# A change to a kernel

A Trainium2 kernel in raw Bass. Each change is traced through the code before it is run; then its result is given, and at the end why.

## The inputs

From the reference program:

~~~python
D_MODEL = 1024
BATCH = 1
SEQ = 256
DEPTH = 2
DEC_BATCH = 8
DEC_SEQ = 4
PAST_LEN = 2048
PAGE_SIZE = 128
A_WIDTH = D_MODEL
A_GROUPS = 8
A_GROUP_DIM = A_WIDTH // A_GROUPS
A_CHUNK = 128
R_HEADS = 4
R_QK_DIM = D_MODEL // R_HEADS
R_V_DIM = 2 * R_QK_DIM
R_QK_WIDTH = R_HEADS * R_QK_DIM
R_V_WIDTH = R_HEADS * R_V_DIM
R_CHUNK = 128
ROPE_BASE = 10000.0
IN_COLS = 2 * A_WIDTH + 2 * R_QK_WIDTH + 2 * R_V_WIDTH + 2 * D_MODEL
N_GROUPS = 4
EXPERTS_PER_GROUP = 8
N_EXPERTS = N_GROUPS * EXPERTS_PER_GROUP
TOP_K = 2
EXPERT_DIM = 256
EPS = 1e-6
kernel_name = "hybrid_gmlp_retention_hmoe_decode_step"
_drawn_inputs = setup_inputs
def setup_inputs(seed: int = 0) -> dict:
    key = jax.random.key(seed)
    ks = jax.random.split(key, 24)
    nrm = jax.random.normal
    D = D_MODEL
    f32 = jnp.float32
    return {
        "x_prompt": nrm(ks[0], (BATCH, SEQ, D), f32),
        "x_sample": nrm(ks[1], (DEC_BATCH, DEC_SEQ, D), f32),
        "state_ret": 0.05 * nrm(ks[2], (DEPTH, DEC_BATCH, R_HEADS, R_QK_DIM, R_V_DIM), f32),
        "c_prompt": nrm(ks[3], (BATCH, D), f32),
        "c_sample": nrm(ks[4], (DEC_BATCH, D), f32),
        "w_mod": 0.5 * D ** -0.5 * nrm(ks[5], (DEPTH, D, 6 * D), f32),
        "b_mod": 0.02 * nrm(ks[6], (DEPTH, 6 * D), f32),
        "norm1_g": 1.0 + 0.02 * nrm(ks[7], (DEPTH, D), f32),
        "w_in": D ** -0.5 * nrm(ks[8], (DEPTH, D, IN_COLS), f32),
        "ln_v_g": 1.0 + 0.02 * nrm(ks[9], (DEPTH, A_WIDTH), f32),
        "ln_v_b": 0.02 * nrm(ks[10], (DEPTH, A_WIDTH), f32),
        "w_s": A_CHUNK ** -0.5 * nrm(ks[11], (DEPTH, A_GROUPS, A_CHUNK, A_CHUNK), f32),
        "b_s": 1.0 + 0.02 * nrm(ks[12], (DEPTH, A_GROUPS, A_CHUNK), f32),
        "w_a_out": A_WIDTH ** -0.5 * nrm(ks[13], (DEPTH, A_WIDTH, D), f32),
        "w_b_out": R_V_WIDTH ** -0.5 * nrm(ks[14], (DEPTH, R_V_WIDTH, D), f32),
        "w_o": D ** -0.5 * nrm(ks[15], (DEPTH, D, D), f32),
        "norm2_g": 1.0 + 0.02 * nrm(ks[16], (DEPTH, D), f32),
        "w_router_group": D ** -0.5 * nrm(ks[17], (DEPTH, D, N_GROUPS), f32),
        "b_router_group": 0.01 * nrm(ks[18], (DEPTH, N_GROUPS), f32),
        "w_router_expert": D ** -0.5 * nrm(ks[19], (DEPTH, D, N_EXPERTS), f32),
        "b_router_expert": 0.01 * nrm(ks[20], (DEPTH, N_EXPERTS), f32),
        "w_gate": D ** -0.5 * nrm(ks[21], (DEPTH, N_EXPERTS, D, EXPERT_DIM), f32),
        "w_up": D ** -0.5 * nrm(ks[22], (DEPTH, N_EXPERTS, D, EXPERT_DIM), f32),
        "w_down": EXPERT_DIM ** -0.5 * nrm(ks[23], (DEPTH, N_EXPERTS, EXPERT_DIM, D), f32),
        "final_g": 1.0 + 0.02 * nrm(jax.random.fold_in(key, 99), (D,), f32),
    }
def setup_inputs(seed=0):
    import zlib
    import numpy as np
    out = dict(_drawn_inputs(seed))
    spreads = {}
    factors = {'ln_v_g': 2.761,
     'ln_v_b': 2.86,
     'b_s': 7.474,
     'norm2_g': 3.329,
     'b_router_group': 8.0,
     'b_router_expert': 6.963,
     'final_g': 2.856}
    for name, (base, spread) in spreads.items():
        noise = np.random.default_rng([zlib.crc32(name.encode()), seed]).standard_normal(out[name].shape)
        drawn = base * np.exp(spread * noise) if base else spread * noise
        out[name] = __import__('jax').numpy.asarray(drawn.astype(out[name].dtype))
    for name, factor in factors.items():
        out[name] = (out[name] * factor).astype(out[name].dtype)
    return out
~~~

## The kernel

This version passes the check below. Parts that the changes do not touch are left out, as marked.

~~~python
import math
from contextlib import ExitStack
import numpy as np
import concourse.bass as bass
from concourse import mybir
D = 1024
SEQ = 256
DEPTH = 2
NB, NT = 8, 4
NS = NB * NT
TOK = SEQ + NS
PAST = 2048
P = 128
KT = D // P
HEADS, DK, DV = 4, 256, 512
QKW, VW = HEADS * DK, HEADS * DV
GROUPS, PER_GROUP, FE = 4, 8, 256
NE = GROUPS * PER_GROUP
# ... lines 19 to 24 left out
PACK = 2 * TOK
HEAD = TOK + CAP
TAIL = PACK - HEAD
HGW = PACK + OCAP
# ... lines 29 to 31 left out
SLOT_STEPS = (
    [("mod", i) for i in range(MODS)] + [(kind, i) for kind in ("v", "u", "ga", "a", "q", "k") for i in range(2)]
    + [("vr", i) for i in range(4)] + [("gr", i) for i in range(4)] + [("st", i) for i in range(NB)]
    + [("gb", 0), ("gb", 1)] + [("b", i) for i in range(4)] + [("o", 0), ("o", 1)]
# ... lines 36 to 41 left out
def layer_steps(l):
    early = [("mod", (0, i)) for i in range(4)] + [("fold", "start"), ("scale", 1), ("affine", 1)] if l == 0 else [("affine", 1)]
    begin = [("rstd", 1)] + early
# ... lines 45 to 50 left out
    columns = [(kind, i) for kind in ("q", "k") for i in range(2)] + [("vr", i) for i in range(4)]
    spread = []
    for n, step in enumerate(columns):
        spread += [step] + late[n:n + 1]
        if n == min(len(late), len(columns) - 1):
            spread += [("fold", "token"), ("scale", 2)]
# ... lines 57 to 64 stand in the diff
    ahead = [("mod", (1, i)) for i in range(4)] if l == 0 else [("mod", (1, 10)), ("mod", (1, 11)), ("busy", 8), ("busy", 6)]
    group = ("fold", "next" if l == 0 else "gate")
    route = (
        [("ssq", 2), ("o", 0), ("o", 1), ahead[0], ("rstd", 2), ahead[1], ("busy", 6), ("affine", 2), ("logits", 0), ("htok", 0)]
        + [ahead[2]] + ([("busy", 3)] if l == 0 else []) + [("place", 0), ahead[3], ("gather", 0), ("offsets", 0), group]
# ... lines 70 to 83 left out
def tiles_of(step, l):
    kind, i = step
    if kind in ("v", "vr", "gr"):
        return ["p0", "p1", "s"]
    if kind in ("u", "ga", "a", "q", "k", "gb", "o"):
        return ["c0", "c1", "c2", "c3"]
    if kind == "mod":
        return ["modp"]
    if kind == "b":
        return ["c0", "c1"]
# ... lines 94 to 109 stand in the diff
    return ["t"]
TILES, used = {}, [0] * 8
def use(key, b):
    TILES[key] = (b, used[b])
    used[b] += 1
# ... lines 115 to 121 left out
for _l in range(DEPTH):
    if _l == 0:
        use((0, "ss1"), YBANK)
    for _s in STEPS[_l]:
        if _s[0] == "ssq":
            use((_l, "ss2"), YBANK)
        if _s == ("st", 0):
# ... lines 129 to 132 left out
        if _s[0] == "mod" or _s[0] == "fold" and waiting is not None and FOLD_OF[waiting[1][1]][0:2] == (_l, _s[1]):
            use_fold(YBANK if _s in (("fold", "next"), ("fold", "gate")) else None)
# ... lines 135 to 150 left out
for _l in range(DEPTH):
    for _s in STEPS[_l]:
        kind, i = _s
# ... lines 154 to 156 left out
        elif _s in SLOT_OF:
            LOADS.append((_l, _s))
            if kind != "st":
                LAST_TILE[_l, _s] = (_l, _s, tiles_of(_s, _l)[-1])
    for _p in range(PAIRS):
        for _q in range(3):
            LOADS.append((_l, ("pair", _p, _q)))
            LAST_TILE[_l, ("pair", _p, _q)] = (_l, ("pair", _p), "gu" if _q < 2 else "y1")
# ... lines 165 to 173 left out
for _key in LOADS:
    if _key[1][0] == "st":
# ... lines 176 to 179 left out
    l, step = key
# ... lines 181 to 183 left out
    if step[0] == "pair":
        return l * LAYER_SLOTS + TOKEN_SLOTS + 3 * step[1] + step[2]
    return l * LAYER_SLOTS + SLOT_OF[step]
CONSTS = {}
_at = 0
# ... lines 189 to 196 stand in the diff
    CONSTS[_name] = (_at, _width)
    _at += _width
CW = _at
CFIRST = P + ROWS + 1
PFIRST = 6 * KT + 2 * KT
PARAMS = {}
_at = 0
for _name, _width in [
    ("bmod", 6 * KT), ("g1", KT), ("g2", KT), ("lng", D), ("lnb", D), ("lngs", 2 * P), ("lnbs", 2 * P),
    ("bs", 8 * P), ("wst", 8 * P), ("bss", 8 * NS), ("wss", 2 * NS), ("wr", KT * 36), ("br", 1),
# ... lines 207 to 209 left out
PW = _at
def decay(head):
    return math.log1p(-(2.0 ** (-5 - head)))
def constants():
    f = np.float32
    c = np.zeros((P, CW), f)
    def put(name, value):
        at, width = CONSTS[name]
        c[:, at:at + width] = np.asarray(value, f).reshape(P, width)
    p = np.arange(P)
    put("ident", np.eye(P))
    put("modfold", (p[:, None] % NS == np.arange(ROWS)[None, :]))
    put("tri", p[:, None] < p[None, :])
    put("tri_copies", p[:, None] < p[None, :] % NS)
    put("tri_incl", p[:, None] <= p[None, :])
    put("fold", (p[:, None] % NS == p[None, :] % NS) * 0.25)
    half = DK // 2
    inv_freq = np.power(f(10000.0), -np.arange(half, dtype=f) / f(half)).astype(f)
    pos = np.concatenate([np.arange(SEQ), np.tile(PAST + np.arange(NT), NB)]).astype(f)
    angle = (inv_freq[:, None] * pos[None, :]).astype(f)
    put("cos", np.cos(angle))
    put("sin", np.sin(angle))
    g = np.array([decay(h) for h in range(HEADS)])
# ... lines 233 to 240 stand in the diff
    h, b, s = p // NS, p % NS // NT, p % NT
    same = (h[:, None] == h[None, :]) & (b[:, None] == b[None, :]) & (s[None, :] >= s[:, None])
# ... lines 243 to 248 stand in the diff
    put("iota8", np.broadcast_to(np.arange(8) - 64, (P, 8)))
    e = np.arange(NE)
    put("iota32", np.broadcast_to(e - 576, (P, NE)))
    put("base32", np.broadcast_to(e * CAP, (P, NE)))
    put("slotcol", p)
    put("eps", np.full(P, EPS))
    put("half", np.full(P, -0.5))
    put("novr", np.broadcast_to(np.arange(NOVER), (P, NOVER)))
    put("gurow", np.broadcast_to(TOKEN_SLOTS + e // 2 * 3 + e % 2, (P, NE)))
    put("drow", np.broadcast_to(TOKEN_SLOTS + e // 2 * 3 + 2, (P, NE)))
    put("dhalf", np.broadcast_to(e % 2, (P, NE)))
    return c
QK_AT = 0
MERGED_AT = QK_AT + 2 * KT * TOK
VV_AT = MERGED_AT + KT * TOK
SG_AT = VV_AT + 2 * VW + DV
WORK = SG_AT + 2 * VW + DV
TURNS = 6
SUM_BANKS = (6, 7, 2, 3, 4, 5)
VARS = 3 + 2 * HEADS + 1
LN_DONE = 3
B_DONE = 2 * HEADS + 1
NORMS = 2 * DEPTH
SAMPLES = slice(SEQ, TOK)
TTILES = ((0, P), (1, P), (2, NS))
def build(nc, stream, consts, params, x_in, c_in, gfin, y_out, state_out, state_sample_out, v_out):
    f32, i32 = mybir.dt.float32, mybir.dt.int32
    ALU, ACT, AX = mybir.AluOpType, mybir.ActivationFunctionType, mybir.AxisListType
    with ExitStack() as ctx:
        def sb(name, shape, dt=f32):
            return ctx.enter_context(nc.sbuf_tensor(name, shape, dt))
        def sem(name):
            return ctx.enter_context(nc.semaphore(name))
        ring = [sb(f"ring{r}", [P, SLOT]) for r in range(RING)]
        cst = sb("cst", [P, CW])
        prm = sb("prm", [P, PW])
        xT = sb("xT", [P, KT, TOK])
        hT = sb("hT", [P, KT, TOK])
        cT = sb("cT", [P, KT, 32])
        mods = sb("mods", [P, DEPTH, 6 * KT, ROWS])
        bias_next = sb("bias_next", [P, 6 * KT])
        scaled = sb("scaled", [P, KT, ROWS])
        modp = sb("modp", [P, 2, 512])
        ones = sb("ones", [P, P])
        spare = sb("spare", [P, 1])
        work = sb("work", [P, WORK])
        rope = sb("rope", [P, 2, TOK])
        stats = sb("stats", [P, 2, 6])
# ... lines 297 to 304 stand in the diff
        novf = sb("novf", [1, 2])
        novi = sb("novi", [1, 2], i32)
        otab = sb("otab", [1, 4, NOVER], i32)
        offi = sb("offi", [1, NE], i32)
        gfs = sb("gfs", [P, KT])
        ovd = sb("ovd", [P, KT * TOK])
        slotcol = sb("slotcol_now", [P, 1])
        ps = [ctx.enter_context(nc.psum_tensor(f"ps{b}", [P, 512], f32)) for b in range(8)]
        def C(name):
            at, width = CONSTS[name]
            return cst[:, at:at + width]
        def R(name):
            at, width = PARAMS[name]
            return prm[:, at:at + width]
        def cut(ap, *shape):
            if len(shape) == 1:
                return ap
            names = "abc"[:len(shape)]
            return ap.rearrange(f"p ({' '.join(names)}) -> p {' '.join(names)}", **dict(zip(names, shape)))
        def W(at, *shape):
            return cut(work[:, at:at + int(np.prod(shape))], *shape)
        qT = W(QK_AT, KT, TOK)
        kT = W(QK_AT + KT * TOK, KT, TOK)
        bT = W(QK_AT, 2 * KT, TOK)
        merged = W(MERGED_AT, KT, TOK)
        vn = W(VV_AT, 2, D)
        vns = W(VV_AT + 2 * D, 2, P)
        uT = W(VV_AT + 2 * D + 2 * P, KT, TOK)
        vr = W(VV_AT, 2, VW)
        vrs = W(VV_AT + 2 * VW, DV)
        sgb = cut(ovd[:, :], KT, TOK)
        sg = W(SG_AT, 2, VW)
        sgs = W(SG_AT + 2 * VW, DV)
        mixed = W(SG_AT, 512)
# ... lines 339 to 345 stand in the diff
            place[0] += int(np.prod(shape))
            return W(at, *shape)
        xs = [W(0, KT, P)]
        ovw = work[:, KT * P:KT * P + SLOT]
        psel = X(3, PACK)
        htok = X(3, D)
# ... lines 352 to 360 left out
        yslot = X(D)
        first_xs = cut(yslot, KT, P)
        part = X(TOK)
        diag = cut(prm[:, bs_at:bs_at + 3 * 4 * P], 3 * 4, P)
        over_hid = cut(ovd[:, 2 * D:2 * D + 4 * 64], 4, 64)
# ... lines 366 to 394 left out
        var_ready = sem("var_ready")
        rstd_ready = sem("rstd_ready")
        ln_ready = sem("ln_ready")
        fold_ready = sem("fold_ready")
        v_stored = sem("v_stored")
# ... lines 400 to 406 stand in the diff
        x_ready = sem("x_ready")
        exp_in = sem("exp_in")
        exp_out = sem("exp_out")
        counts_ready = sem("counts_ready")
        offsets_ready = sem("offsets_ready")
# ... lines 412 to 428 left out
        def wait_reads(eng, keys, free=None):
            least = {}
            for key in keys:
                b, u = TILES[key]
                least[b] = max(least.get(b, 0), u + 1)
            if free is not None:
                b, u = TILES[free]
                least[b] = max(least.get(b, 0), u)
            for b, value in least.items():
                if value > 0:
                    eng.wait_ge(acc_free[b], value)
        def wait_free(pe, key, reads=()):
            wait_reads(pe, reads, free=key)
            return ps[bank(key)]
        def wait_made(eng, key):
            b, u = TILES[key]
            eng.wait_ge(acc_ready[b], u + 1)
            return ps[b]
        def made(ins, key):
            ins.then_inc(acc_ready[bank(key)], 1)
        def taken(ins, key):
            ins.then_inc(acc_free[bank(key)], 1)
# ... lines 451 to 454 left out
        def tiles(l, step, names):
            return [(l, step, name) for name in names]
        def mod_of(l):
            return mods[:, l, :, :]
        def row(ap, index):
            return ap[bass.ds(index, 1), :, :].rearrange("o p w -> (o p) w")
        block = ctx.enter_context(nc.Block())
        @block.sync
        def _(sp):
            def load(n):
                sp.dma_start(ring[n % RING][:, :], row(stream, row_of(LOADS[n]))).then_inc(slot_loaded[n % RING], 16)
            def load_half(n, half):
                cols = slice(half * SLOT // 2, (half + 1) * SLOT // 2)
                landed = rest_of_slot if half else slot_loaded
                sp.dma_start(ring[n % RING][:, cols], row(stream, row_of(LOADS[n]))[:, cols]).then_inc(landed[n % RING], 16)
            sp.dma_start(cT[:, :, :], c_in).then_inc(c_loaded, 16)
            sp.dma_start(xT[:, :, :], x_in).then_inc(x_loaded, 16)
            sp.dma_start(prm[:, 0:PFIRST], params[0, :, 0:PFIRST]).then_inc(head_loaded, 16)
# ... lines 473 to 476 left out
            for n in range(RING, len(LOADS)):
                if n == RING + 1:
                    sp.dma_start(cst[:, CFIRST:CW], consts[:, CFIRST:CW]).then_inc(rest_loaded, 16)
                    sp.dma_start(gfs[:, :], gfin).then_inc(rest_loaded, 16)
                    sp.dma_start(prm[:, PFIRST:PW], params[0, :, PFIRST:PW]).then_inc(params_loaded[0], 16)
# ... lines 482 to 499 left out
            sp.wait_ge(rf_stored, 16 * HEADS * DEPTH)
        @block.gpsimd
        def _(pool):
# ... lines 503 to 505 left out
            def inverse_root(l, n):
# ... lines 507 to 512 left out
                pool.tensor_tensor(rstd[:, m:m + 1], rstd[:, m:m + 1], C("half"), ALU.pow).then_inc(rstd_ready, 1)
            for l in range(DEPTH):
                if l > 0:
                    pool.wait_ge(x_ready, (norm_of(l, 1) - 1) * KT + 1)
                    pool.dma_start(prm[:, PFIRST:PW], params[l, :, PFIRST:PW]).then_inc(params_loaded[l], 16)
                pool.wait_ge(params_loaded[l], 16)
                wss = cut(R("wss"), 2, NS)
                mask = C("mixmask").rearrange("p (o t) -> p o t", o=1).broadcast_to([P, 2, NS])
                pool.tensor_tensor(wss, wss, mask, ALU.mult).then_inc(mask_ready, 1)
# ... lines 522 to 525 left out
                for step in STEPS[l]:
# ... lines 527 to 531 left out
                    elif step == ("lnfold", 1):
# ... lines 533 to 535 left out
                        pool.dma_start(row(v_out, l), work[:, VV_AT + 2 * D:VV_AT + 2 * D + 2 * P]).then_inc(v_stored, 16)
                        pool.memset(prm[:, ln_at:ln_at + 2 * D], 0.0).then_inc(qm_zero, 1)
                    elif kind == "st":
                        if i == 0:
                            wait_reads(pool, [(l, ("kts", 0), "t")])
                        for b in range(2) if i == 0 else range(i + 1, min(i + 2, NB)):
                            if b >= 2:
                                wait_made(pool, (l, ("st", b - 2), f"1{HEADS - 1}"))
                            pool.tensor_tensor(kzm[:, b % 2, :], kzs[:, :], C("zetas")[:, b:b + 1].broadcast_to([P, DK]), ALU.mult).then_inc(kzm_ready, 1)
# ... lines 545 to 561 left out
                if l + 1 < DEPTH:
                    pool.dma_start(prm[:, 0:PFIRST], params[l + 1, :, 0:PFIRST]).then_inc(head_next, 16)
                first = pool.value_load(novi[0:1, 0:1], min_val=0, max_val=DEPTH * NOVER)
                number = pool.value_load(novi[0:1, 1:2], min_val=0, max_val=NOVER)
                with pool.If(number > 0):
                    wait_made(pool, (l, ("pair", 0), f"g{KT // 2 - 1}"))
                    with pool.Fori(0, number) as n:
# ... lines 569 to 574 left out
                        pool.dma_start(ovw, row(stream, l * LAYER_SLOTS + gu)).then_inc(over_gu_loaded, 16)
                        pool.wait_ge(over_down_made, o + 1)
                        pool.dma_start(ovd[:, 0:2 * D], halves[bass.ds(l * LAYER_SLOTS + dn, 1), bass.ds(half, 1), :, :].rearrange("s q p w -> (s q p) w")).then_inc(over_down_loaded, 16)
# ... lines 578 to 582 left out
        def _(pe):
            pending = []
            def mm(out, lhsT, rhs, start, stop, **k):
                return nc.tensor.matmul(out, lhsT, rhs, start=start, stop=stop, **k)
# ... lines 587 to 647 left out
            def gather(keys, four, cols, at):
                for k in range(4 * four, 4 * four + 4):
                    out = wait_free(pe, keys[k % 4]) if at == 0 else ps[bank(keys[k % 4])]
# ... lines 651 to 666 left out
            for l in range(DEPTH):
                for step in STEPS[l]:
# ... lines 669 to 704 left out
                    elif kind == "mix":
# ... lines 706 to 713 left out
                        made(last, (l, step, "t"))
                    elif kind == "mixs":
                        pe.wait_ge(ln_ready, l * LN_DONE + 3)
                        out = wait_free(pe, (l, step, "t"))
                        for s in range(2):
                            last = mm(out[:, s * NS:s * NS + NS], vns[32 * i:32 * i + 32, s, :],
                                      R("wss")[32 * i:32 * i + 32, s * NS:s * NS + NS], True, True)
                        made(last, (l, step, "t"))
                    elif kind == "kts":
                        out = wait_free(pe, (l, step, "t"), [(l, (m, s), f"c{c}") for m in "qk" for s in range(2) for c in range(4)])
                        for dt in range(2):
                            for h in range(HEADS):
                                last = mm(out[32 * h:32 * h + 32, dt * P:dt * P + P], kT[:, 2 * h + dt, SAMPLES], C("ident"),
                                          True, True, skip_group_check=True)
                        made(last, (l, step, "t"))
                    elif kind == "scs":
                        out = wait_free(pe, (l, step, "t"))
                        for dt in range(2):
                            for h in range(HEADS):
                                last = mm(out[32 * h:32 * h + 32, 0:NS], kT[:, 2 * h + dt, SAMPLES], qT[:, 2 * h + dt, SAMPLES],
                                          dt == 0, dt == 1, skip_group_check=True)
                        made(last, (l, step, "t"))
                    elif kind == "kt":
                        out = wait_free(pe, (l, step, "t"))
                        for c in range(2):
                            for dt in range(2):
                                last = transposed(out[:, (2 * c + dt) * P:(2 * c + dt) * P + P], kT[:, 2 * i + dt, c * P:c * P + P], C("ident"))
                        made(last, (l, step, "t"))
                    elif kind == "sc":
# ... lines 743 to 771 stand in the diff
                            wait_free(pe, (l, "ysample"), [(l, ("scs", 0), "t")] + [(l, ("vr", m), "s") for m in range(4)])
                            mm(out[:, :], scs[:, :], vrs, True, False, skip_group_check=True)
                            pe.wait_ge(qm_ready, l + 1)
                        state = cut(slot(l, step)[:, :], HEADS, 2, DV)
                        def outer(dt):
                            for h in range(HEADS):
                                wait_free(pe, (l, step, f"{dt}{h}"))
                            for h in range(HEADS):
                                key = (l, step, f"{dt}{h}")
                                made(mm(ps[bank(key)][:, :], kzm[32 * h:32 * h + 32, i % 2, dt * P:dt * P + P],
                                        vrs[32 * h:32 * h + 32, :], True, True), key)
                        for dt in range(2):
                            for h in range(HEADS):
                                last = mm(out[32 * h:32 * h + 32, :], qm[:, i, 2 * h + dt, :], state[:, h, dt, :],
                                          False, i == NB - 1 and dt == 1, skip_group_check=True)
                            if i == NB - 1 and dt == 1:
                                made(last, (l, "ysample"))
                            if dt == 0:
                                pe.wait_ge(kzm_ready, l * NB + i + 1)
                            outer(dt)
                    elif kind == "bts":
# ... lines 793 to 796 left out
                        made(last, (l, step, "t"))
# ... lines 798 to 848 left out
                    elif kind == "gather":
                        pe.wait_ge(sel_ready, l * 2 + 1)
                        for four in range(2):
# ... lines 852 to 857 left out
                            else:
                                wait_reads(pe, tiles(l, ("htok", 0), [f"h{j}" for j in range(5)]))
# ... lines 860 to 862 left out
                for p in range(PAIRS):
# ... lines 864 to 876 left out
                    if p == 0:
# ... lines 878 to 885 left out
                        with pe.If(number > 0):
                            wait_reads(pe, tiles(l, pair, [f"g{n}" for n in range(KT // 2)] + ["bc0", "bc1", "bc2"]))
# ... lines 888 to 913 left out
                    if p >= 1:
                        wait_reads(pe, tiles(l, ("pair", p - 1), ("y0", "y1")))
# ... lines 916 to 923 left out
                    w = cut(slot(l, ("pair", p, 2))[:, :], 2, 2, D)
                    wait_rest(l, ("pair", p, 2))
                    for half in range(2):
# ... lines 927 to 931 left out
                        made(last, (l, pair, f"y{half}"))
# ... lines 933 to 935 left out
                wait_reads(pe, tiles(l, ("pair", PAIRS - 1), ("y0", "y1")))
# ... lines 937 to 947 left out
        def _(act):
            def apply(out, in_, func, **k):
                return act.activation(out, in_, func, **k)
            def store_state(l, b):
                wait_reads(act, [(l, ("st", b), f"1{HEADS - 1}")])
# ... lines 953 to 960 stand in the diff
                else:
                    act.wait_ge(x_ready, (m - 1) * KT + f + 1)
                apply(square[2 - (m + 1) % 2][:, f, :], xT[:, f, :], ACT.Square).then_inc(square_ready, 1)
            def load_sqrt():
                apply(spare[:, :], C("eps"), ACT.Sqrt)
            def root(key):
                out = wait_made(act, key)
                taken(apply(rms, out[:, 0:TOK], ACT.Sqrt, scale=1.0 / D, bias=C("eps")), key)
            def mod_out(l, step):
                out = wait_made(act, (l, step, "modp"))
                taken(apply(modp[:, MOD_TURN[step[1]] % 2, :], out[:, :], ACT.Copy), (l, step, "modp"))
            def silu_gate(out, dst, experts):
                gate = cut(out, experts, 2, 64)[:, :, 0, :]
                return apply(dst, gate, ACT.Silu)
            def windows(l, p):
                if p == 0:
                    act.wait_ge(offsets_ready, l + 1)
                    wait_reads(act, tiles(l, ("gather", 0), [f"g{k}" for k in range(KT)]))
                if p == 1:
                    wait_reads(act, tiles(l, ("pair", 0), [f"g{k}" for k in range(KT // 2)]))
                    act.wait_ge(tables_ready, l + 1)
                at = [act.value_load(offi[0:1, 2 * p + q:2 * p + q + 1], min_val=0, max_val=PACK) for q in range(2)]
                for q in range(2):
                    last = apply(xs_of(p)[:, :, CAP * q:CAP * q + CAP], hg[:, :, bass.ds(at[q], CAP)], ACT.Copy)
                last.then_inc(xs_ready, 1)
            act.wait_ge(c_loaded, 16)
            apply(cT[:, :, :], cT[:, :, :], ACT.Silu).then_inc(silu_c_ready, 1)
            act.wait_ge(head_loaded, 48)
            load_sqrt()
            for l in range(DEPTH):
                n_var = 3
                for step in STEPS[l]:
# ... lines 993 to 1009 left out
                    elif kind == "v":
                        for tt in range(2):
                            out = wait_made(act, (l, step, f"p{tt}"))
                            taken(apply(vn[:, tt, i * 512:i * 512 + 512], out[:, :], ACT.Gelu_apprx_tanh), (l, step, f"p{tt}"))
                        out = wait_made(act, (l, step, "s"))
                        taken(apply(vns[:, i, :], out[:, 0:P], ACT.Gelu_apprx_tanh), (l, step, "s"))
                    elif kind == "u":
                        if l == 0 and i == 0:
                            act.wait_ge(rest_loaded, 32)
                        for c in range(4):
                            out = wait_made(act, (l, step, f"c{c}"))
                            taken(apply(uT[:, 4 * i + c, :], out[:, 0:TOK], ACT.Gelu_apprx_tanh), (l, step, f"c{c}"))
                    elif kind in ("ga", "gb"):
                        dst = merged if kind == "ga" else sgb
                        for c in range(4):
                            out = wait_made(act, (l, step, f"c{c}"))
                            taken(apply(dst[:, 4 * i + c, :], out[:, 0:TOK], ACT.Sigmoid), (l, step, f"c{c}"))
                    elif kind in ("vr", "gr"):
                        if step == ("vr", 0):
                            act.wait_ge(v_stored, l * 16 + 16)
                        dst, dsts, func = (vr, vrs, ACT.Copy) if kind == "vr" else (sg, sgs, ACT.Silu)
                        for tt in range(2):
                            out = wait_made(act, (l, step, f"p{tt}"))
                            heads = cut(dst[:, tt, :], HEADS, DV)[:, :, i * P:i * P + P]
                            taken(apply(heads, cut(out[:, :], HEADS, P), func), (l, step, f"p{tt}"))
                        out = wait_made(act, (l, step, "s"))
                        taken(apply(dsts[:, i * P:i * P + P], out[:, 0:P], func), (l, step, "s"))
                    elif kind == "st" and i >= 1:
                        store_state(l, i - 1)
                    elif kind == "kts":
                        out = wait_made(act, (l, step, "t"))
# ... lines 1041 to 1062 stand in the diff
                        wait_reads(act, [(l, "ysample")])
                        act.wait_ge(rstd_ready, l * VARS + n_var + 1)
                        apply(sgs, sgs, ACT.Copy, scale=rstd[:, n_var % 2:n_var % 2 + 1]).then_inc(b_ready, 1)
                        n_var += 1
                    elif kind == "bts":
                        out = wait_made(act, (l, step, "t"))
                        for c in range(4):
                            dst = bT.rearrange("p (h c) t -> p h c t", c=4)[:, :, c, SAMPLES]
                            last = apply(dst, cut(out[:, c * P:c * P + P], HEADS, NS), ACT.Copy)
                        taken(last, (l, step, "t"))
                    elif kind == "bt" and i % 2 == 0:
                        out = wait_made(act, (l, step, "t"))
                        tt, q = i // 4, i % 4
                        taken(apply(bT[:, 4 * q:4 * q + 4, tt * P:tt * P + P], cut(out[:, :], 4, P), ACT.Copy), (l, step, "t"))
# ... lines 1077 to 1081 left out
                    elif kind == "logits":
                        out = wait_made(act, (l, step, "lg"))
                        apply(lgs[0:36, 0:2, :], cut(out[0:36, 0:SEQ], 2, P), ACT.Identity, bias=R("br")[0:36, :])
                        copies = cut(out[0:36, SAMPLES], 1, NS).broadcast_to([36, 4, NS])
                        taken(apply(cut(lgs[0:36, 2, :], 4, NS), copies, ACT.Identity, bias=R("br")[0:36, :]), (l, step, "lg"))
                    elif kind == "htok":
                        for j in range(5):
                            out = wait_made(act, (l, step, f"h{j}"))
                            if j < 4:
                                tt, half = j // 2, j % 2
                                taken(apply(htok[:, tt, half * 512:half * 512 + 512], out[:, :], ACT.Copy), (l, step, f"h{j}"))
                            else:
                                taken(apply(htok[:, 2, 0:2 * P], out[:, 0:2 * P], ACT.Copy), (l, step, f"h{j}"))
                    elif kind == "gather":
                        for n in range(2):
                            act.wait_ge(exp_in, l * 2 + n + 1)
                            if n == 0:
                                apply(eg, g4, ACT.Exp).then_inc(exp_out, 1)
                            else:
                                apply(col[:, 8, :], col[:, 7, :], ACT.Exp).then_inc(exp_out, 1)
# ... lines 1102 to 1106 left out
                for p in range(PAIRS):
# ... lines 1108 to 1110 left out
                    if p == 0:
# ... lines 1112 to 1121 left out
                        with act.If(number > 0):
                            wait_reads(act, tiles(l, pair, [f"g{k}" for k in range(KT // 2)]))
                            with act.Fori(0, number) as n:
# ... lines 1125 to 1127 left out
                                apply(xs[0][:, :, :], hg[:, :, bass.ds(at, OCAP)], ACT.Copy).then_inc(over_xs_ready, 1)
# ... lines 1129 to 1131 left out
                                apply(hidT[:, :], ps[3][:, 0:2 * P], ACT.Copy).then_inc(over_hidden, 1)
                                act.wait_ge(over_down_made, o + 2)
                                apply(yslot[:, 0:512], ps[4][:, :], ACT.Copy).then_inc(over_hidden, 1)
# ... lines 1135 to 1140 left out
                    out = wait_made(act, (l, pair, "y0"))
# ... lines 1142 to 1153 left out
        def _(dve):
# ... lines 1155 to 1189 left out
            def scale(l, n):
# ... lines 1191 to 1219 left out
                        dve.tensor_scalar(psel[:, tt, cols], C("iota")[:, cols], packed[:, 0, tt:tt + 1], None, ALU.is_equal)
# ... lines 1221 to 1223 left out
                        last = dve.scalar_tensor_tensor(sel, C("iota")[:, cols], packed[:, 1, tt:tt + 1], sel, ALU.is_equal, ALU.add)
# ... lines 1225 to 1283 left out
            def places(l):
# ... lines 1285 to 1301 left out
                dve.tensor_copy(nbb[0:NE, :], diff[0:NE, 2:3].broadcast_to([NE, P])).then_inc(counts_ready, 1)
# ... lines 1303 to 1317 left out
            def offsets(l):
# ... lines 1319 to 1340 left out
                dve.wait_ge(rf_stored, (l + 1) * 16 * HEADS)
# ... lines 1342 to 1376 left out
            for l in range(DEPTH):
                n_var = 3
                for step in STEPS[l]:
# ... lines 1380 to 1465 left out
                    elif kind in ("q", "k"):
                        dst = qT if kind == "q" else kT
                        for pair in range(2):
# ... lines 1469 to 1471 left out
                            y1, y2 = dst[:, 2 * h, :], dst[:, 2 * h + 1, :]
                            dve.tensor_tensor(y1, x1, C("cos"), ALU.mult)
# ... lines 1474 to 1477 left out
                            taken(dve.tensor_tensor(y1, y1, rope[:, 0, :], ALU.subtract), (l, step, f"c{2 * pair}"))
                            taken(dve.tensor_tensor(y2, y2, rope[:, 1, :], ALU.add), (l, step, f"c{2 * pair + 1}"))
                            settle()
                    elif kind == "scs":
                        dve.wait_ge(qm_zero, l + 1)
                        xis = C("xis").rearrange("p (m b t) -> p m b t", m=KT, b=NB)
                        for b in range(NB):
                            last = dve.tensor_tensor(qm[:, b, :, NT * b:NT * b + NT], qT[:, :, SEQ + NT * b:SEQ + NT * b + NT], xis[:, :, b, :], ALU.mult)
                        last.then_inc(qm_ready, 1)
                        out = wait_made(dve, (l, step, "t"))
                        each = out[:, 0:NS].rearrange("p (o t) -> p o t", o=1).broadcast_to([P, HEADS, NS])
# ... lines 1489 to 1498 stand in the diff
                        settle()
                        out = wait_made(dve, key)
                        moments_of([out[:, :]], n_var, l)
                        settle()
                        rows = sg[:, c, i * DV:i * DV + DV]
                        if step == ("r1", 0):
# ... lines 1505 to 1515 stand in the diff
                            for h in range(HEADS):
                                key = (l, step, f"{dt}{h}")
                                out = wait_made(dve, key)
                                taken(dve.scalar_tensor_tensor(state[:, h, dt, :], state[:, h, dt, :], math.exp(decay(h) * NT), out[:, :], ALU.mult, ALU.add), key)
                    elif kind == "ysum":
# ... lines 1521 to 1531 left out
                    elif kind == "b":
                        for c in range(2):
                            f = 2 * i + c
                            if f == 0:
                                wait_reads(dve, [(l, ("gb", s), f"c{cc}") for s in range(2) for cc in range(4)])
# ... lines 1537 to 1552 left out
                for p in range(PAIRS):
# ... lines 1554 to 1558 left out
                    if p == 0:
                        wait_reads(dve, tiles(l, pair, ("bc0", "bc1", "bc2")))
# ... lines 1561 to 1592 left out
                    out = wait_made(dve, (l, pair, "y1"))
                    taken(dve.tensor_copy(yslot[:, 512:1024], out[:, :]), (l, pair, "y1"))
# ... lines 1595 to 1629 left out
        for (kind, i), n in SLOT_OF.items():
# ... lines 1631 to 1659 left out
        def put(name, value):
            at, width = PARAMS[name]
            params[ll][:, at:at + width] = value.reshape(P, width)
# ... lines 1663 to 1707 left out
~~~

## The check

Each version is built for the chip and then run in the instruction-level simulator with its race detector on. The run must end, and the outputs must be finite and agree with the reference within bounds. A version can fail by a data race, a semaphore race, a deadlock, NaN or inf, wrong values, a read of memory that it has not written, or a refusal by the build. The simulator fills memory that was never written with NaN and refuses most reads of bytes that still belong to an earlier tile.

## Change 1, to the kernel above

~~~diff
--- before.py
+++ after.py
@@ -57,8 +57,8 @@
     retention = (
         [("kts", 0), ("scs", 0), ("kt", 0), ("sc", 0)]
         + [("gr", 0), ("st", 0), ("gr", 1), ("st", 1), ("gr", 2), ("st", 2), ("gr", 3), ("st", 3)]
-        + [("r1", 0), ("gb", 0), ("st", 4), ("y", 0), ("kt", 1), ("sc", 1), ("st", 5), ("r1", 1), ("y", 1)]
-        + [("kt", 2), ("sc", 2), ("st", 6), ("r1", 2), ("y", 2), ("kt", 3), ("sc", 3), ("st", 7), ("r1", 3), ("y", 3)]
+        + [("r1", 0), ("gb", 0), ("st", 4), ("y", 0), ("f", 0), ("fout", 0), ("kt", 1), ("sc", 1), ("st", 5), ("r1", 1), ("y", 1), ("f", 1), ("fout", 1)]
+        + [("kt", 2), ("sc", 2), ("st", 6), ("r1", 2), ("y", 2), ("f", 2), ("fout", 2), ("kt", 3), ("sc", 3), ("st", 7), ("r1", 3), ("y", 3), ("f", 3), ("fout", 3)]
         + [("ysum", 0), ("gb", 1), ("bts", 0)] + [("bt", i) for i in range(8)]
         + [("b", i) for i in range(4)]
     )
@@ -94,16 +94,18 @@
     if kind == "st":
         return [f"{dt}{h}" for dt in range(2) for h in range(HEADS)]
     if kind == "r1":
-        return ["r0", "r1", "y0"]
+        return ["y0"]
     if kind == "y":
-        return ["y1", "f0", "f1"]
+        return ["y1"]
+    if kind == "f":
+        return ["f0", "f1"]
     if kind == "htok":
         return ["lgt"] + [f"h{j}" for j in range(5)]
     if kind == "place":
         return ["pos", "cnt"]
     if kind == "gather":
         return [f"g{k}" for k in range(KT // 2)] + ["ob"] + [f"g{k}" for k in range(KT // 2, KT)]
-    if kind in ("ysum", "offsets", "ssq", "scale", "affine", "fold", "rstd", "busy"):
+    if kind in ("ysum", "offsets", "ssq", "scale", "affine", "fold", "rstd", "busy", "fout"):
         return []
     if kind == "logits":
         return ["lg"]
@@ -189,8 +191,8 @@
 for _name, _width in [
     ("ident", P), ("modfold", ROWS), ("eps", 1),
     ("tri", P), ("tri_incl", P), ("tri_copies", P), ("fold", P), ("cos", TOK), ("sin", TOK),
-    ("decay", HEADS * P), ("xi", HEADS * P), ("xis", 2 * HEADS * NS), ("masks", P), ("mixmask", NS),
-    ("zeta", HEADS), ("zetas", NB), ("iota", PACK), ("iota4", 4), ("iota8", 8), ("iota32", NE),
+    ("decay", 2 * HEADS * P), ("xis", 2 * HEADS * NS), ("masks", P), ("mixmask", NS),
+    ("zeta", HEADS), ("zeta0", HEADS), ("zetas", NB), ("iota", PACK), ("iota4", 4), ("iota8", 8), ("iota32", NE),
     ("base32", NE), ("slotcol", 1), ("half", 1), ("novr", NOVER), ("gurow", NE),
     ("drow", NE), ("dhalf", NE),
 ]:
@@ -233,8 +235,8 @@
     d = p[None, :] - p[:, None]
     scale = DK ** -0.5
     dec = np.where(d[:, None, :] >= 0, np.exp(g[None, :, None] * np.maximum(d, 0)[:, None, :]), 0.0) * scale
-    put("decay", dec)
-    put("xi", np.broadcast_to(np.exp(g[:, None] * (p + 1.0)), (P, HEADS, P)))
+    cross = np.exp(g[None, :, None] * (P + d)[:, None, :]) * scale
+    put("decay", np.concatenate([dec, cross], axis=2))
     t4 = np.arange(NT)
     xis = np.broadcast_to(np.exp(g[:, None] * (t4 + 1.0))[None, :, None, None, :], (P, HEADS, 2, NB, NT))
     put("xis", xis)
@@ -243,6 +245,7 @@
     put("masks", np.where(same, np.exp(g[h][:, None] * np.maximum(s[None, :] - s[:, None], 0)), 0.0) * scale)
     put("mixmask", same[:NS, :NS][p % NS])
     put("zeta", np.exp(g[None, :] * (P - 1.0 - p[:, None])) * scale)
+    put("zeta0", np.exp(g[None, :] * (2 * P - 1.0 - p[:, None])) * scale)
     put("zetas", (b[:, None] == np.arange(NB)[None, :]) * np.exp(g[h] * (NT - 1.0 - s))[:, None] * scale)
     put("iota", np.broadcast_to(np.arange(PACK), (P, PACK)))
     put("iota4", np.broadcast_to(np.arange(4) - 64, (P, 4)))
@@ -297,8 +300,7 @@
         moments = sb("moments", [P, 4, 2])
         rstd = sb("rstd", [P, 2])
         kz = sb("kz", [P, 2, DK])
-        scT = sb("scT", [P, 2, P])
-        qx = sb("qx", [P, 2, P])
+        scT = sb("scT", [P, 3, P])
         kzs = sb("kzs", [P, DK])
         kzm = sb("kzm", [P, 2, DK])
         scs = sb("scs", [P, P])
@@ -339,7 +341,7 @@
         rms = rope[:, 1, :]
         ln_at, bs_at = PARAMS["lng"][0], PARAMS["bs"][0]
         qm = cut(prm[:, ln_at:ln_at + 2 * D], NB, KT, NS)
-        r1 = cut(prm[:, bs_at:bs_at + 2 * D], 2, 2, DV)
+        rf = cut(prm[:, bs_at:bs_at + 2 * D], 2, 2, DV)
         place = [0]
         def X(*shape):
             at = place[0]
@@ -400,7 +402,6 @@
         mask_ready = sem("mask_ready")
         qm_zero = sem("qm_zero")
         qm_ready = sem("qm_ready")
-        qx_ready = sem("qx_ready")
         kzm_ready = sem("kzm_ready")
         rf_stored = sem("rf_stored")
         b_ready = sem("b_ready")
@@ -743,29 +744,25 @@
                         out = wait_free(pe, (l, step, "t"))
                         for c in range(2):
                             for dt in range(2):
-                                last = mm(out[:, c * P:c * P + P], kT[:, 2 * i + dt, c * P:c * P + P],
-                                          qT[:, 2 * i + dt, c * P:c * P + P], dt == 0, dt == 1)
+                                last = mm(out[:, 2 * c * P:2 * P + c * P], kT[:, 2 * i + dt, c * P:c * P + P],
+                                          qT[:, 2 * i + dt, c * P:2 * P], dt == 0, dt == 1)
                         made(last, (l, step, "t"))
                     elif kind == "r1":
                         values = vr[:, 0, i * DV:i * DV + DV]
-                        for dt in range(2):
-                            key = (l, step, f"r{dt}")
-                            out = wait_free(pe, key, [(l, ("kt", i), "t")] + [(l, ("vr", n), t) for n in range(4) for t in ("p0", "p1")])
-                            made(mm(out[:, :], kz[:, 0, dt * P:dt * P + P], values, True, True), key)
-                        out = wait_free(pe, (l, step, "y0"), [(l, ("sc", i), "t")])
+                        out = wait_free(pe, (l, step, "y0"), [(l, ("sc", i), "t")] + [(l, ("vr", n), t) for n in range(4) for t in ("p0", "p1")])
                         made(mm(out[:, :], scT[:, 0, :], values, True, True), (l, step, "y0"))
                     elif kind == "y":
-                        values = vr[:, 1, i * DV:i * DV + DV]
                         out = wait_free(pe, (l, step, "y1"))
-                        mm(out[:, :], scT[:, 1, :], values, True, False)
-                        pe.wait_ge(qx_ready, l * HEADS + i + 1)
+                        for c in range(2):
+                            last = mm(out[:, :], scT[:, 1 + c, :], vr[:, c, i * DV:i * DV + DV], c == 0, c == 1)
+                        made(last, (l, step, "y1"))
+                    elif kind == "f":
+                        keys = kz
                         for dt in range(2):
-                            wait_reads(pe, [(l, ("r1", i), f"r{dt}")])
-                            last = mm(out[:, :], qx[:, dt, :], r1[:, i % 2, dt, :], False, dt == 1)
-                        made(last, (l, step, "y1"))
-                        for dt in range(2):
-                            out = wait_free(pe, (l, step, f"f{dt}"))
-                            made(mm(out[:, :], kz[:, 1, dt * P:dt * P + P], values, True, True), (l, step, f"f{dt}"))
+                            out = wait_free(pe, (l, step, f"f{dt}"), [(l, ("kt", i), "t")])
+                            for c in range(2):
+                                last = mm(out[:, :], keys[:, c, dt * P:dt * P + P], vr[:, c, i * DV:i * DV + DV], c == 0, c == 1)
+                            made(last, (l, step, f"f{dt}"))
                     elif kind == "st":
                         out = ps[YBANK]
                         if i == 0:
@@ -953,8 +950,8 @@
                 r = LOAD_AT[l, ("st", b)] % RING
                 act.dma_start(row(state_sample_out, l * NB + b), ring[r][:, :]).then_inc(state_stored[r], 16)
             def store_final(l, h):
-                wait_reads(act, tiles(l, ("y", h), ("f0", "f1")))
-                act.dma_start(row(state_out, l * HEADS + h), r1[:, h % 2, :, :].rearrange("p d e -> p (d e)")).then_inc(rf_stored, 16)
+                wait_reads(act, tiles(l, ("f", h), ("f0", "f1")))
+                act.dma_start(row(state_out, l * HEADS + h), rf[:, h % 2, :, :].rearrange("p d e -> p (d e)")).then_inc(rf_stored, 16)
             def square_of(m, f):
                 if m == 0:
                     act.wait_ge(x_loaded, 16)
@@ -1041,22 +1038,26 @@
                         taken(apply(kzs[:, :], out[:, 0:DK], ACT.Copy), (l, step, "t"))
                     elif kind == "kt":
                         out = wait_made(act, (l, step, "t"))
-                        taken(apply(kz[:, :, :], cut(out[:, :], 2, DK), ACT.Copy, scale=C("zeta")[:, i:i + 1]), (l, step, "t"))
+                        keys = kz
+                        apply(keys[:, 0, :], out[:, 0:DK], ACT.Copy, scale=C("zeta0")[:, i:i + 1])
+                        taken(apply(keys[:, 1, :], out[:, DK:2 * DK], ACT.Copy, scale=C("zeta")[:, i:i + 1]), (l, step, "t"))
                     elif kind in ("r1", "y"):
                         if kind == "r1":
                             if i >= 2:
                                 act.wait_ge(rf_stored, l * (16 * HEADS) + 16 * (i - 1))
                             if i >= 1:
                                 store_final(l, i - 1)
-                            for dt in range(2):
-                                out = wait_made(act, (l, step, f"r{dt}"))
-                                taken(apply(r1[:, i % 2, dt, :], out[:, :], ACT.Copy), (l, step, f"r{dt}"))
                         c = 0 if kind == "r1" else 1
                         wait_reads(act, [(l, step, f"y{c}")])
                         act.wait_ge(rstd_ready, l * VARS + n_var + 1)
                         rows = sg[:, c, i * DV:i * DV + DV]
                         apply(rows, rows, ACT.Copy, scale=rstd[:, n_var % 2:n_var % 2 + 1]).then_inc(b_ready, 1)
                         n_var += 1
+                    elif kind == "fout":
+                        for dt in range(2):
+                            key = (l, ("f", i), f"f{dt}")
+                            out = wait_made(act, key)
+                            taken(apply(rf[:, i % 2, dt, :], out[:, :], ACT.Copy), key)
                     elif kind == "ysum":
                         store_final(l, HEADS - 1)
                         store_state(l, NB - 1)
@@ -1489,10 +1490,9 @@
                         taken(dve.tensor_tensor(cut(scs[:, :], HEADS, NS), each, cut(C("masks"), HEADS, NS), ALU.mult), (l, step, "t"))
                     elif kind == "sc":
                         out = wait_made(dve, (l, step, "t"))
-                        mask = C("decay")[:, i * P:i * P + P].rearrange("p (o t) -> p o t", o=1).broadcast_to([P, 2, P])
-                        taken(dve.tensor_tensor(scT[:, :, :], cut(out[:, 0:2 * P], 2, P), mask, ALU.mult), (l, step, "t"))
-                        xi = C("xi")[:, i * P:i * P + P].rearrange("p (o t) -> p o t", o=1).broadcast_to([P, 2, P])
-                        dve.tensor_tensor(qx[:, :, :], qT[:, 2 * i:2 * i + 2, P:2 * P], xi, ALU.mult).then_inc(qx_ready, 1)
+                        mask = C("decay")[:, 2 * i * P:2 * i * P + 2 * P]
+                        dve.tensor_tensor(scT[:, 0:2, :], cut(out[:, 0:2 * P], 2, P), cut(mask, 2, P), ALU.mult)
+                        taken(dve.tensor_tensor(scT[:, 2, :], out[:, 2 * P:3 * P], mask[:, 0:P], ALU.mult), (l, step, "t"))
                     elif kind in ("r1", "y"):
                         c = 0 if kind == "r1" else 1
                         key = (l, step, f"y{c}")
@@ -1505,11 +1505,6 @@
                             wait_reads(dve, [(l, ("gr", n), t) for n in range(4) for t in ("p0", "p1")])
                         taken(dve.scalar_tensor_tensor(rows, out[:, :], moments[:, n_var % 2, 0:1], rows, ALU.subtract, ALU.mult), key)
                         n_var += 1
-                        if kind == "y":
-                            for dt in range(2):
-                                out = wait_made(dve, (l, step, f"f{dt}"))
-                                r = r1[:, i % 2, dt, :]
-                                taken(dve.scalar_tensor_tensor(r, r, math.exp(decay(i) * P), out[:, :], ALU.mult, ALU.add), (l, step, f"f{dt}"))
                     elif kind == "st":
                         state = cut(ring[LOAD_AT[l, step] % RING][:, :], HEADS, 2, DV)
                         for dt in range(2):
~~~

### Trace

1. Hunks in order.
- Steps: `("f", i)` and `("fout", i)` follow each `("y", i)`.
- `tiles_of`: r1 gives y0, y gives y1, f gives f0 and f1, fout gives none. Four r tiles become zero per pair of heads, and the bank turns shift.
- Consts: `decay` is twice as wide, `xi` goes, `zeta0` comes.
- `constants()`: new `cross` and `zeta0` values.
- SBUF: `scT` becomes [P,3,P] and `qx` goes. `r1` is renamed `rf`, over the same bytes of `prm`.
- Semaphore `qx_ready` goes.
- PE: sc, r1, y and f are rewritten.
- ACT: `store_final`, kt, r1 and fout.
- DVE: sc writes three blocks, and the f combine goes.

2. Constant shapes. `dec` is (128,4,128) and `cross` is (128,4,128). Concatenated on axis 2 they give (128,4,256), or 1024 columns, equal to `2 * HEADS * P`. The old decay plus xi was also 1024. `zeta0` adds 4 columns. `CFIRST = P + ROWS + 1` covers ident, modfold and eps, which stay in front. SBUF changes by +16 +512 -1024 bytes, so it shrinks.

3. Does the mask slice pick the right head? `C("decay")[:, 2 * i * P:2 * i * P + 2 * P]` for i=3 takes columns 768 to 1023, which is head 3 with dec then cross. `scT[:, 0:2, :]` multiplies score columns 0:128 by dec and 128:256 by cross. `scT[:, 2, :]` takes columns 256:384 with `mask[:, 0:P]`, dec again. The next question is what those score columns hold.

4. PE sc: c=0 writes `out[:, 0:256]` from kT chunk 0 and `qT[..., 0:256]`. c=1 writes `out[:, 256:384]` from kT chunk 1 and `qT[..., 128:256]`. Widths match on both sides, and 384 fp32 fits one 2 KiB bank. The start at c=1 clears the bits of the whole bank (the Trainium skill, PSUM page). By then c=0 has done both dt, so no open sum is lost and its data stays. The blocks are (k0,q0), (k0,q1) and (k1,q1), which is what step 3 needs.

5. Arithmetic of the output. Formerly chunk 1 took the state with `zeta` = exp(g(127-i))·scale times `xi` = exp(g(j+1)). The product is exp(g(128+j-i))·scale. The new `cross` is exp(g(P+d))·scale with d=j-i, the same value. At j=0, i=127 the exponent factor is 1, so the distance is never negative. y then sums `scT[:, 1]` with `vr[:, 0]` (start) and `scT[:, 2]` with `vr[:, 1]` (stop). The output agrees.

6. Arithmetic of the state. Formerly `r1 * exp(decay*128) + f`, so chunk 0 keys had exp(g(127-p+128)). `zeta0` is exp(g(255-p))·scale. kt applies it to `out[:, 0:DK]`, which by `(2 * c + dt) * P` is c=0, and plain `zeta` to the second half. f sums c=0 with start and c=1 with stop into one bank, for each dt. The combine that DVE did is covered, and fout only copies.

7. Does PE read scT before DVE has finished it? r1 waits `[(l, ("sc", i), "t")]`. The taken increment sits on the second DVE product, and DVE's queue is strict FIFO, so the first product is complete too. y needs no wait of its own, being later on PE. Reuse: head 1's DVE write waits for `("sc", 1)` made, a matmul issued after y 0 and f 0. Matmuls complete in program order (the Trainium skill, TensorE page), so scT's readers are finished.

8. r1 no longer waits for kt or for the r tiles. Who now guards kz? f does, with `wait_free(pe, ..., [(l, ("kt", i), "t")])`. ACT's `taken` is on its second kz write, and ACT is FIFO. Overwrite by head i+1: ACT waits for `("kt", i+1)` made, which PE issues after `("f", i)`, since f comes before kt in the step list. For head 0 and head 3 the same order holds. The vr waits for p0 and p1 moved to r1's y0, and y and f follow on the same queue.

9. qx removal. Both sides go: the PE `wait_ge(qx_ready, ...)` and the DVE increment. DVE's remaining read of qT is the qm product, whose `qm_ready` PE waits at st 0. ACT writes bT over qT and kT only after `wait_made` on bts, issued after sc 3 and every st. No reader of qT is left unordered among the printed lines.

10. rf region: `prm[:, bs_at:bs_at + 2 * D]` lies over bs and wst. The first write moves from r1 0 to fout 0, on ACT, after `wait_made` of f0. PE has by then issued every mix, and r1's sc wait has put DVE past its earlier steps. The write is later and better ordered than it was.

11. rf reuse, run by hand in layer 0.
- r1 0 does nothing with rf; fout 0 writes rf[0].
- r1 1 calls `store_final(0)`, which waits for f 0 to be freed. ACT freed it itself at fout 0, earlier in its own stream, so this self-wait is met and cannot deadlock. fout 1 writes rf[1].
- r1 2 waits `rf_stored` ≥ 16 with only store 0 issued, so the value is unambiguous. It then issues store 1, and fout 2 overwrites rf[0].
- r1 3 waits 32, with stores 0 and 1 issued. It issues store 2, and fout 3 overwrites rf[1].
- ysum stores head 3.

The total is 64 per layer. DVE's `wait_ge(rf_stored, (l + 1) * 16 * HEADS)` at offsets holds back the diag bytes and layer 1. Sync's final 128 is met.

12. Could the new order deadlock? At head 0:
- PE issues y0, gb, st 4, y1, f0, f1, kt 1.
- ACT serves r1, gb, the state store, y, fout, kt in that order.
- DVE serves r1, st 4, y, sc.

PE's f needs kt 0 freed, an earlier ACT step. ACT's fout needs f made, and PE gets there without anything ACT does later. ACT's y waits for DVE's y1 and for Pool's rstd, and neither rests on f. kt 1 takes a bank last held by a tile of st 4, and DVE frees it at st 4. st takes four banks at once, all last held by tiles that PE has made earlier. Nothing closes a cycle.

13. Accounting of tiles. f tiles are now freed by ACT instead of DVE on `acc_free[b]`. Each bank's next tile waits for the full earlier count, so one tile per bank is outstanding and increments cannot be confused. Each tile is made once and freed once: y0 and y1 by DVE, f0 and f1 by ACT. The bank assignment lines are left out, as are Pool's branches for r1 and y. The printed waits are by key, so a shift of turns carries through them.

14. Variances: DVE and ACT both still step `n_var` at r1 and y, eight per layer, matching `VARS`. ACT's scaling precedes fout, so rstd slots are released in the old order.

15. Operands. Each DVE product has one PSUM input and one SBUF input at partition 0, all fp32. The ACT scale is a [P,1] column. The stationary operands have 128 columns, and the moving ones 128, 256 or 512. All of this suits the engines.

16. Weighing. The riskiest new access is kz, held from kt until f and rewritten at the next kt. It is closed by f standing before `("kt", i + 1)` on PE plus ACT's `wait_made`. rf's turn is closed by the `rf_stored` wait at r1. The algebra matches in both output and state. The doubt left is in unseen lines that might name `xi` or the old r and f tiles. The forecast is a pass.

Verdict before the run: it passes the check (chance of passing: 89 in 100).

### Result

The version passed the check. It also gave the right result on a Trainium2 chip.

## Why change 1 passed

A near version failed with a semaphore race:

~~~text
SemaphoreRace: Activation (I-7425) waits for semaphore $153 rf_stored >= 16, which can be met by Activation (I-7399) (incremented it to 16) and also by Activation (I-7417) (incremented it to 32): on hardware the wait may pass after either.
~~~

From that version to this one:

~~~diff
--- before.py
+++ after.py
@@ -1044,4 +1044,6 @@
                     elif kind in ("r1", "y"):
                         if kind == "r1":
+                            if i >= 2:
+                                act.wait_ge(rf_stored, l * (16 * HEADS) + 16 * (i - 1))
                             if i >= 1:
                                 store_final(l, i - 1)
@@ -1053,6 +1055,4 @@
                         n_var += 1
                     elif kind == "fout":
-                        if i >= 2:
-                            act.wait_ge(rf_stored, l * (16 * HEADS) + 16 * (i - 1))
                         for dt in range(2):
                             key = (l, ("f", i), f"f{dt}")
~~~

The place most easily broken is the turn of `rf`. `fout` now copies head i into `rf[:, i % 2, ...]`, so the DMA of head i-2 must have finished reading that half. In `r1`, `act.wait_ge(rf_stored, l * (16 * HEADS) + 16 * (i - 1))` stands before `store_final(l, i - 1)`. At i=2 in layer 0 it asks for 16 while only head 0's store is out. At i=3 it asks for 32 while only heads 0 and 1 have been issued.

The near version held the same wait in `fout`, after `r1` had issued the next store. Its message names I-7425 waiting for 16, met by I-7399 (to 16) or by I-7417 (to 32). These are likely the stores of heads 0 and 1. The value then does not show that head 0's store is complete. The DMA skill page gives the chip's reason: two DMAs in flight on one semaphore can fill each other's count, because up to 16 engines finish independently. Corruption of the near version on a chip is not run.

The arithmetic also holds: `cross` equals the old `zeta` times `xi`, and `zeta0` carries the extra exp(g·128).

The trace in hindsight. The forecast was right. Step 11 decided it: it placed each `rf_stored` wait before the next store is issued, which is exactly what the near version lost. Step 13 rested on left-out bank assignment and Pool branches, and step 16 left open unseen uses of `xi` or the old tiles. The passing build and run settle both for this version, and the right result on the chip agrees. Steps 7 and 8 closed the reuse of `scT` and `kz` with printed lines; step 12's order of the queues also leaned on the left-out bank turns and Pool branches, which the passing run settles.

To carry over. When a DMA store and the wait guarding its double buffer are spread over different steps, list which stores are already issued at each wait. With one shared semaphore, a wait for an older store that asks for less than the total of the stores issued must come before the next store is issued, unless the next store is itself ordered after the older store's completion.
